# A change to a kernel

A Trainium2 kernel in raw Bass. Each change is traced through the code before it is run; then its result is given, and at the end why.

## The inputs

From the reference program:

~~~python
D_MODEL = 1024
BATCH = 1
SEQ = 2048
DEPTH = 1
DEC_BATCH = 1
DEC_SEQ = 64
PAST_LEN = 512
CHUNK = 64
D_MIX = D_MODEL
D_SSD = D_MIX // 2
P_SSD = 64
H_SSD = D_SSD // P_SSD
G_SSD = 2
HG_SSD = H_SSD // G_SSD
N_STATE = 64
CONV_W = 4
D_CONV = D_SSD + 2 * G_SSD * N_STATE
D_ATT = D_MIX - D_SSD
HD_ATT = 64
H_ATT = D_ATT // HD_ATT
Q_BLOCK = 128
D_IN = D_SSD + D_CONV + H_SSD + 3 * D_ATT + H_ATT
N_EGROUPS = 4
EXPERTS_PER_GROUP = 4
N_EXPERTS = N_EGROUPS * EXPERTS_PER_GROUP
TOP_K = 2
D_EXPERT = D_MODEL // 2
MOE_BLOCK = 256
EPS = 1e-6
NEG_BIG = -1e30
kernel_name = 'hymba_ssd_fox_hmoe_stream_step'
~~~

The reference program's inputs, by name, type and shape:

~~~text
x_prompt: float32 [1, 2048, 1024]
x_sample: float32 [1, 64, 1024]
c_prompt: float32 [1, 1024]
c_sample: float32 [1, 1024]
cache_k: float32 [1, 1, 512, 8, 64]
cache_v: float32 [1, 1, 512, 8, 64]
cache_logf: float32 [1, 1, 512, 8]
state_conv: float32 [1, 1, 3, 768]
state_ssm: float32 [1, 1, 8, 64, 64]
norm1_w: float32 [1, 1024]
w_ada: float32 [1, 1024, 6144]
b_ada: float32 [1, 6144]
w_in: float32 [1, 1024, 2832]
conv_w: float32 [1, 4, 768]
conv_b: float32 [1, 768]
dt_bias: float32 [1, 8]
a_log: float32 [1, 8]
d_skip: float32 [1, 8]
ssd_norm_w: float32 [1, 512]
f_bias: float32 [1, 8]
attn_norm_w: float32 [1, 512]
w_out: float32 [1, 1024, 1024]
norm2_w: float32 [1, 1024]
w_rg: float32 [1, 1024, 4]
b_rg: float32 [1, 4]
w_re: float32 [1, 4, 1024, 4]
b_re: float32 [1, 4, 4]
w_gate: float32 [1, 16, 1024, 512]
w_up: float32 [1, 16, 1024, 512]
w_down: float32 [1, 16, 512, 1024]
final_norm_w: float32 [1024]
w_ada_f: float32 [1024, 2048]
b_ada_f: float32 [2048]
~~~

## The kernel

This version passes the check below. Parts that the changes do not touch are left out, as marked.

~~~python
from contextlib import ExitStack
import concourse.bass as bass
from concourse import mybir
F32 = mybir.dt.float32
F32R = mybir.dt.float32r
I32 = mybir.dt.int32
U32 = mybir.dt.uint32
ACT = mybir.ActivationFunctionType
ALU = mybir.AluOpType
AX = mybir.AxisListType
P = 128
D = 1024
KD = D // P
SEQ = 2048
DEC = 64
PAST = 512
NT_P = SEQ // P
NT = NT_P + 1
NT_K = NT + PAST // P
TP = NT * P
TK = NT_K * P
H = 8
HD = 64
NST = 64
DS = 512
# ... lines 26 to 28 left out
CA = DS + DC
C_DT = CA
C_Q = C_DT + H
C_F = C_Q + 3 * DS
WA = CA + 2 * H
WB = 3 * DS
NE = 16
NG = 4
FE = 512
# ... lines 38 to 44 left out
def stage_semaphores(nc, ctx, prefix):
# ... lines 46 to 50 left out
    def sem(name):
        handles.append(nc.alloc_semaphore(prefix + name))
        return handles[-1]
# ... lines 54 to 80 left out
        sb = lambda n, s, d=F32: ctx.enter_context(nc.sbuf_tensor(n, s, d))
# ... lines 82 to 88 left out
        sem = stage_semaphores(nc, ctx, "m_")
# ... lines 90 to 94 left out
        ps = [ctx.enter_context(nc.psum_tensor(f"mod_ps{i}", [P, 512], F32)) for i in range(3)]
        wsrc = a["w_ada"][0].rearrange("(k p) n -> p k n", p=P)
        wfsrc = a["w_ada_f"].rearrange("(k p) n -> p k n", p=P)
        row = lambda x: x.rearrange("(j p) -> j p", p=P)
        block = ctx.enter_context(nc.Block())
        load, round_hi, take_lo, split = load_split_weights(ctx, nc, sem, "wa", chunks, w_hi, w_lo, WA)
# ... lines 101 to 190 left out
    loaded = [sem(f"stage_loaded{s}") for s in range(2)]
# ... lines 192 to 194 left out
    def load(sp):
        for k in range(KD):
            if k >= 2:
                sp.wait_ge(split, k - 1)
            for lo, hi, src in chunks[k]:
                sp.dma_start(stage[:, k % 2, lo:hi], src).then_inc(loaded[k % 2], 16)
# ... lines 201 to 213 left out
def ssd_weights(nc, ctx, a):
    chunks = [[(0, CA + H, a["w_in"][0][k * P:(k + 1) * P, 0:CA + H]),
               (CA + H, WA, a["w_in"][0][k * P:(k + 1) * P, C_F:C_F + H])] for k in range(KD)]
    return chunks, [ctx.enter_context(nc.sbuf_tensor(n, [P, KD, WA], F32R)) for n in ("wa_hi", "wa_lo")]
def ssd_branch(nc, c, a, weights):
    GW = WA // 3
    with ExitStack() as ctx:
        sb = lambda n, s, d=F32: ctx.enter_context(nc.sbuf_tensor(n, s, d))
        sem = stage_semaphores(nc, ctx, "a_")
# ... lines 223 to 241 left out
        pb = lambda n, w: ctx.enter_context(nc.psum_tensor(n, [P, w], F32))
        p_h, p_zx, p_xs, p_s, p_y = pb("p_h", 1024), pb("p_zx", 1536), pb("p_xs", 512), pb("p_s", 512), pb("p_y", 512)
# ... lines 244 to 323 left out
        def _(pe):
# ... lines 325 to 394 left out
            def ssm_out(tiles):
                pe.wait_ge(st_ready, tiles + 1)
                pe.wait_ge(y_ready, tiles + 1)
                for g in range(2):
                    for j in range(2):
                        at = (2 * g + j) * P
# ... lines 401 to 418 left out
        def _(act):
# ... lines 420 to 484 left out
            def ssm_out(n):
# ... lines 486 to 488 left out
                for g in range(2):
                    cols = slice(g * NST, (g + 1) * NST)
# ... lines 491 to 519 left out
        def _(dve):
# ... lines 521 to 540 left out
            def step(i, nxt=True, front=True, back=True, group=0):
                if nxt and not back:
                    mean_square(i)
                if back:
# ... lines 545 to 549 left out
                    for t in range(CW):
                        for q in range(NC):
                            w = c.vcol[:, V_CW + NC * t + q:V_CW + NC * t + q + 1]
                            src = xraw[:, q, t:t + P]
# ... lines 554 to 589 left out
                if back:
# ... lines 591 to 603 left out
                    for g in range(2):
                        rows = slice(g * NST, (g + 1) * NST)
# ... lines 606 to 608 left out
                    for g in range(2):
                        rows = slice(g * NST, (g + 1) * NST)
# ... lines 611 to 615 left out
                    for g in range(2):
                        rows = slice(g * NST, (g + 1) * NST)
# ... lines 618 to 620 left out
                if front:
# ... lines 622 to 643 left out
                    rows = slice(0, P)
                    if isinstance(i, int) and i == LAST:
                        dve.memset(dt[DEC:P, :], 0.0)
                        dve.memset(dA[DEC:P, :], 0.0)
                        rows = slice(0, DEC)
# ... lines 649 to 667 left out
            for g in range(2):
                rows = slice(g * NST, (g + 1) * NST)
# ... lines 670 to 673 left out
def qkv_weights(nc, ctx, a):
    chunks = [[(0, WB, a["w_in"][0][k * P:(k + 1) * P, C_Q:C_Q + WB])] for k in range(KD)]
    return chunks, [ctx.enter_context(nc.sbuf_tensor(n, [P, KD, WB], F32R)) for n in ("wb_hi", "wb_lo")]
def forget_sums(nc, c, a, chunks, w_hi, w_lo):
    with ExitStack() as ctx:
        sb = lambda n, s, d=F32: ctx.enter_context(nc.sbuf_tensor("f_" + n, s, d))
        sem = stage_semaphores(nc, ctx, "f_")
        ones, F = sb("ones", [H, TK]), sb("sum", [H, TK])
        hi, lo = sb("hi", [H, TK], F32R), sb("lo", [H, TK], F32R)
        cl, clt = sb("cl", [P, PAST // P, H]), sb("clt", [H, PAST])
        ps = ctx.enter_context(nc.psum_tensor("f_ps", [P, PAST], F32))
        ps_f = ctx.enter_context(nc.psum_tensor("f_psf", [P, NT_K * H], F32))
        cl_loaded, cl_T, ones_set, cl_out, scanned, neg_ready, hi_ready, lo_ready, f_T, stored = map(sem, (
            "cl_loaded", "cl_T", "ones_set", "cl_out", "scanned", "neg_ready", "hi_ready", "lo_ready", "f_T", "stored"))
        block = ctx.enter_context(nc.Block())
        load, round_hi, take_lo, split = load_split_weights(ctx, nc, sem, "wb", chunks, w_hi, w_lo, WB)
# ... lines 690 to 712 left out
        def _(dve):
# ... lines 714 to 717 left out
            dve.tensor_tensor_scan(F[:, 0:SEQ], ones[:, 0:SEQ], c.logf_t[:, 0:SEQ], 0.0, ALU.mult, ALU.add).then_inc(scanned, 1)
            dve.wait_ge(cl_out, 1)
            dve.tensor_tensor_scan(F[:, TP:TK], ones[:, TP:TK], clt[:], 0.0, ALU.mult, ALU.add).then_inc(scanned, 1)
            dve.wait_ge(scanned, 2)
            dve.tensor_tensor_scan(F[:, SEQ:TP], ones[:, SEQ:TP], c.logf_t[:, SEQ:TP], F[:, TK - 1:TK], ALU.mult, ALU.add).then_inc(scanned, 1)
# ... lines 723 to 731 left out
def qkv_projection(nc, c, a, weights):
    N2 = 2 * P
    with ExitStack() as ctx:
        sb = lambda n, s, d=F32: ctx.enter_context(nc.sbuf_tensor("b_" + n, s, d))
        sem = stage_semaphores(nc, ctx, "b_")
# ... lines 737 to 747 left out
        NCH = SEQ // N2
        src_k = lambda t, n=2: a["cache_k"][0, 0, t * P:(t + n) * P].rearrange("(t p) h d -> p t (h d)", p=P)
        @block.sync
        def _(sp):
            def load_h(n, s, first=False, tiles=2):
                if not first:
                    sp.wait_ge(v_done, n * 2 - 2)
                for dst, src in ((h_hi, c.h_hi), (h_lo, c.h_lo)):
                    sp.dma_start(dst[:, s, 0:tiles].bitcast(F32).rearrange("p t k m -> p t (k m)"),
                                 src[bass.ds(n * 2, tiles)].rearrange("t p d -> p t d")).then_inc(h_loaded[s], 16)
            def store(n, tiles=2, cache=None):
                tok = bass.ds(n * N2, tiles * P) if cache is None else slice(TP + cache * P, TP + cache * P + N2)
                w = tiles * P
                qrows = lambda t: t.rearrange("(j p) t -> p j t", p=P)
                sp.wait_ge(lo_ready, n * 1 + 1)
                for t, dq, dk in ((qk_hi, c.q_hi, c.k_hi), (qk_lo, c.q_lo, c.k_lo)):
                    if cache is None:
                        sp.dma_start(qrows(dq)[:, :, tok], t[:, 0:4, 0:w].bitcast(F32)).then_inc(qk_stored, 16)
                    sp.dma_start(qrows(dk)[:, :, tok], t[:, 4:8, 0:w].bitcast(F32)).then_inc(qk_stored, 16 if cache is None else 32)
                if cache is None:
                    sp.wait_ge(v_out, n * 2 + 2)
                    if tiles == 2:
                        kd = a["k_prompt"][0, 0, tok].rearrange("(t p) h d -> p t (h d)", p=P)
                        vd = a["v_prompt"][0, 0, tok].rearrange("(t p) h d -> p t (h d)", p=P)
                        ks, vs = k_rows[:], v[:]
                    else:
                        kd, vd = (a[x][0, 0].rearrange("p h d -> p (h d)") for x in ("k_sample", "v_sample"))
                        ks, vs = k_rows[0:DEC, 0], v[0:DEC, 0]
                    sp.dma_start(vd, vs).then_inc(rows_stored, 16)
                    sp.dma_start(c.v[bass.ds(n * 2, tiles)].rearrange("t p d -> p t d"), v[:, 0:tiles]).then_inc(rows_stored, 16)
                    sp.wait_ge(k_out, n * 1 + 1)
                    sp.dma_start(kd, ks).then_inc(rows_stored, 16)
# ... lines 780 to 788 left out
            store(NCH, tiles=1)
            for m in range(2):
                if m:
                    sp.wait_ge(kT_done, NCH + 1 + m)
                else:
                    sp.wait_ge(rows_stored, 48 * (NCH + 1))
                sp.dma_start(k_rows[:], src_k(2 * m)).then_inc(cache_loaded, 16)
                store(NCH + 1 + m, cache=2 * m)
            sp.wait_ge(qk_stored, 64 * (NCH + 3))
            sp.wait_ge(rows_stored, 48 * (NCH + 1))
        @block.tensor
        def _(pe):
            def chunk(n, s, loaded, first=False):
                pe.wait_ge(h_loaded[s], loaded)
                for j in range(8):
                    if not first or j >= 4:
                        pe.wait_ge(col_out, n * 8 + j - 3)
                    cols = slice(j * P, (j + 1) * P)
                    for k in range(KD):
                        last = product3(pe, banks[j % 4][:, 0:N2].rearrange("p (t m) -> p t m", m=P), w_hi[:, k, cols], w_lo[:, k, cols],
# ... lines 809 to 820 left out
                for t in range(2):
                    for j in range(4):
                        last = pe.transpose(banks[6 + t][:, j * P:(j + 1) * P], qk[:, 4 + j, t * P:(t + 1) * P], c.ident[:])
                last.then_inc(kT_done, 1)
            chunk(0, 0, 32, first=True)
            chunk(1, 1, 32)
            with pe.Fori(1, NCH // 2) as m:
                for s in range(2):
                    chunk(m * 2 + s, s, m * 32 + 32)
            chunk(NCH, 0, 32 * (NCH // 2 + 1))
            for m in range(2):
                n = NCH + 1 + m
                pe.wait_ge(cache_loaded, 16 * (m + 1))
                pe.wait_ge(k_out, n)
                for t in range(2):
                    for j in range(4):
                        last = pe.transpose(banks[6 + t][:, j * P:(j + 1) * P], k_rows[:, t, j * P:(j + 1) * P], c.ident[:])
                last.then_inc(kT_done, 1)
        @block.scalar
        def _(act):
            def round_qk(n, first=False, cache=False):
# ... lines 842 to 847 left out
                act.activation(qk_hi[:], qk[:], ACT.Copy).then_inc(hi_ready, 1)
            def chunk(n, first=False):
                for j in range(8):
# ... lines 851 to 854 left out
                    act.activation(qk[:, j, :], banks[j % 4][:, 0:N2], ACT.Copy, scale=HD ** -0.5 if j < 4 else 1.0).then_inc(col_out, 1)
                for t in range(2):
# ... lines 857 to 859 left out
                    act.activation(v[:, t, :], banks[4 + t][:], ACT.Copy).then_inc(v_out, 1)
                round_qk(n, first)
                act.wait_ge(kT_done, n * 1 + 1)
                for t in range(2):
                    last = act.activation(k_rows[:, t, :], banks[6 + t][:], ACT.Copy)
                last.then_inc(k_out, 1)
            chunk(0, first=True)
            with act.Fori(1, NCH + 1) as n:
                chunk(n)
            for m in range(2):
                n = NCH + 1 + m
                act.wait_ge(kT_done, n + 1)
                act.wait_ge(lo_ready, n)
                for t in range(2):
                    last = act.activation(qk[:, 4:8, t * P:(t + 1) * P], banks[6 + t][:].rearrange("p (j m) -> p j m", m=P), ACT.Copy)
                last.then_inc(k_out, 1)
                round_qk(n, cache=True)
        @block.vector
        def _(dve):
            def chunk(n):
                dve.wait_ge(hi_ready, n * 1 + 1)
                dve.tensor_tensor(qk_lo[:], qk[:], qk_hi[:].bitcast(F32), ALU.subtract).then_inc(lo_ready, 1)
            with dve.Fori(0, NCH + 3) as n:
                chunk(n)
# ... lines 884 to 1147 stand in the diff
    with ExitStack() as ctx:
        sb = lambda n, s, d=F32: ctx.enter_context(nc.sbuf_tensor("d_" + n, s, d))
        sem = stage_semaphores(nc, ctx, "d_")
        w_hi, w_lo = sb("w_hi", [P, KD, D], F32R), sb("w_lo", [P, KD, D], F32R)
        wr = sb("wr", [P, KD, R])
        mix, mixn, junk = sb("mix", [P, D]), sb("mixn", [P, D]), sb("junk", [P, D])
        st = sb("st", [P, 12])
        m32 = sb("m32", [P, KD, P])
        m_hi, m_lo = sb("m_hi", [P, 2, KD, P], F32R), sb("m_lo", [P, 2, KD, P], F32R)
        rows = sb("rows", [P, 2, 3, D])
        x, x2, h2 = sb("x", [P, 2, D]), sb("x2", [P, D]), sb("h2", [P, D])
        hT, lgT = sb("hT", [P, KD, P]), sb("lgT", [R, P])
        p_m = ctx.enter_context(nc.psum_tensor("d_pm", [P, 1024], F32))
        p_o = ctx.enter_context(nc.psum_tensor("d_po", [P, 1024], F32))
        p_t = ctx.enter_context(nc.psum_tensor("d_pt", [P, 1024], F32))
        p_l = ctx.enter_context(nc.psum_tensor("d_pl", [P, 512], F32))
        p_lt = ctx.enter_context(nc.psum_tensor("d_plt", [P, 512], F32))
        (mix_loaded, small_loaded, ssq, ms, ln, rs, mixn_ready, mT_done, m32_act, m32_dve, hi_ready, lo_ready, prod_done,
         gated, x2_ready, x2_stored, ssq2, ms2, ln2, rs2, h2_scaled, h2_ready, h2_stored, hT_done, hT_act, hT_dve, lg_done, lg_out,
# ... lines 1167 to 1171 left out
        chunks = [[(0, D, a["w_out"][0][k * P:(k + 1) * P, :])] for k in range(KD)]
        block = ctx.enter_context(nc.Block())
        load, round_hi, take_lo, split = load_split_weights(ctx, nc, sem, "wd", chunks, w_hi, w_lo, D)
        LAST = NT - 1
        def steps(step):
            def run(eng):
                for t in range(-2, 4):
                    step(t, t % 2, t // 2)
                with eng.Fori(2, (NT - 3) // 2) as m:
# ... lines 1181 to 1187 left out
        def wait(eng, s, n):
            if not (isinstance(n, int) and n <= 0):
                eng.wait_ge(s, n)
        @block.sync
        def _(sp):
            def load_mix(i):
                wait(sp, mixn_ready, i)
                sp.dma_start(mix[:], c.mix[bass.ds(i, 1)].rearrange("o p d -> (o p) d")).then_inc(mix_loaded, 16)
            def load_x(i, s):
# ... lines 1197 to 1200 left out
                else:
                    sp.dma_start(x[:, s], a["x_prompt"][0, bass.ds(i * P, P), :]).then_inc(x_loaded[s], 16)
            def step(t, s, pair):
# ... lines 1204 to 1209 left out
                if is_tile(t - 1):
                    sp.wait_ge(x2_ready, t)
                    sp.dma_start(c.x2[bass.ds(t * 1 - 1, 1)].rearrange("o p d -> (o p) d"), x2[:]).then_inc(x2_stored, 16)
                    sp.wait_ge(h2_ready, t)
                    sp.dma_start(c.h2[bass.ds(t * P - P, P), :], h2[:]).then_inc(h2_stored, 16)
            load_mix(0)
            load(sp)
# ... lines 1217 to 1220 left out
            for g in range(2):
                for r, m in enumerate((M_G1, M_SC2, M_SH2)):
                    sp.dma_start(rows[:, g, r, :], mod_row(c, g, m)).then_inc(small_loaded, 16)
            steps(step)(sp)
# ... lines 1225 to 1227 left out
        def _(pe):
            def turn(i):
# ... lines 1230 to 1232 left out
                for k in range(KD):
                    last = pe.transpose(p_m[:, k * P:(k + 1) * P], mixn[:, k * P:(k + 1) * P], c.ident[:])
                last.then_inc(mT_done, 1)
            def product(i, s, half):
                wait(pe, gated, i * 2 - 1 + half)
                cols = slice(half * 512, (half + 1) * 512)
                for k in range(KD):
                    if half == 0 and k % 4 == 0:
# ... lines 1241 to 1257 left out
            def turn_logits(i):
                pe.wait_ge(lg_out, i + 1)
                wait(pe, lg_ready, i)
                pe.sem_inc(lg_turning, 1)
                pe.transpose(p_lt[:, 0:R], lgT[:], c.ident[0:R, 0:R]).then_inc(lgT_done, 1)
# ... lines 1263 to 1280 left out
        def _(act):
# ... lines 1282 to 1284 left out
            def root2(i):
# ... lines 1286 to 1288 left out
                act.activation(st[:, 11:12], st[:, 10:11], ACT.Exp, scale=-0.5).then_inc(rs2, 1)
# ... lines 1290 to 1295 left out
            def round_m(i, s):
                wait(act, prod_done, i * 2 - 2)
                act.wait_ge(m32_act, i + 1)
                act.activation(m_hi[:, s, 0:4, :], m32[:, 0:4, :], ACT.Copy).then_inc(hi_ready, 1)
                act.wait_ge(m32_dve, i + 1)
                act.activation(m_hi[:, s, 4:8, :], m32[:, 4:8, :], ACT.Copy).then_inc(hi_ready, 1)
            def scale(i):
                act.wait_ge(mix_loaded, i * 16 + 16)
                for half in range(2):
                    cols = slice(half * DS, (half + 1) * DS)
# ... lines 1306 to 1310 left out
                act.activation(st[:, 6:8], st[:, 4:6], ACT.Exp, scale=-0.5).then_inc(rs, 1)
# ... lines 1312 to 1334 left out
        def _(dve):
# ... lines 1336 to 1353 left out
            def normalize(i):
# ... lines 1355 to 1358 left out
                for half in range(2):
                    cols = slice(half * DS, (half + 1) * DS)
                    last = dve.tensor_scalar(mixn[:, cols], mix[:, cols], st[:, 6 + half:7 + half], None, ALU.mult)
                last.then_inc(mixn_ready, 1)
            def residual(i, s, pair):
                group = 1 if isinstance(i, int) and i == LAST else 0
                wait(dve, x2_stored, i * 16)
                for half in range(2):
                    cols = slice(half * 512, (half + 1) * 512)
# ... lines 1368 to 1399 left out
        sb = lambda n, k, f, d: ctx.enter_context(nc.sbuf_tensor("x_" + n, [P, k, f], d))
# ... lines 1401 to 1405 left out
def routing(nc, c, a, weights):
    BIG = 1e30
    with ExitStack() as ctx:
        sb = lambda n, s, d=F32: ctx.enter_context(nc.sbuf_tensor("r_" + n, s, d))
        sem = stage_semaphores(nc, ctx, "r_")
# ... lines 1411 to 1415 left out
        base, slot = sb("base", [P, NT + 1, NE]), sb("slot", [P, NT, NE])
# ... lines 1417 to 1426 left out
        col = lambda s: v[:, s, :]
# ... lines 1428 to 1553 left out
def experts(nc, c, a, weights):
    KF = FE // P
    with ExitStack() as ctx:
        sb = lambda n, s, d=F32: ctx.enter_context(nc.sbuf_tensor("x_" + n, s, d))
        sem = stage_semaphores(nc, ctx, "e_")
        (raw_g, g_hi, g_lo, _, _), (raw_u, u_hi, u_lo, _, _), (raw_d, d_hi, d_lo, _, _) = weights.gate, weights.up, weights.down
        tok, to, rows = sb("tok", [P, 2], I32), sb("to", [P, 2], I32), sb("rows", [P, D])
# ... lines 1561 to 1564 left out
        ps = lambda n, w: ctx.enter_context(nc.psum_tensor("x_" + n, [P, w], F32))
        p_g, p_u, p_x, p_m, p_d = ps("pg", FE), ps("pu", FE), ps("px", D), ps("pm", FE), ps("pd", D)
# ... lines 1567 to 1588 left out
        def _(sp):
            def load(e):
                for raw, src, n, loaded, split in ((raw_g, a["w_gate"][0], KD, g_loaded, g_split),
                                                   (raw_u, a["w_up"][0], KD, u_loaded, u_split),
                                                   (raw_d, a["w_down"][0], KF, d_loaded, d_split)):
                    w = src[bass.ds(e, 1)].rearrange("o (k p) f -> p (o k) f", p=P)
                    for q in range(2):
                        ks = slice(q * n // 2, (q + 1) * n // 2)
                        sp.wait_ge(split, e * 2 - 1 + q)
                        sp.dma_start(raw[:, ks, :], w[:, ks, :]).then_inc(loaded[q], 16)
# ... lines 1599 to 1801 left out
        sb = lambda n, s, d=F32: ctx.enter_context(nc.sbuf_tensor("z_" + n, s, d))
        sem = stage_semaphores(nc, ctx, "z_")
        rows = sb("rows", [P, 2, 3, D])
# ... lines 1805 to 1811 left out
        y_loaded, x2_loaded, stored = ([sem(f"{w}{s}") for s in range(2)] for w in ("y_loaded", "x2_loaded", "stored"))
# ... lines 1813 to 1819 left out
            def load(i, s):
                n = DEC if isinstance(i, int) and i == LAST else P
                sp.wait_ge(y_weighed, i + 1)
                for k, y in enumerate((y1, y2)):
                    sp.dma_start(y[0:n, s, :], c.y_tok[bass.ds(i * P + k * TP, n), :]).then_inc(y_loaded[s], 16)
                sp.wait_ge(x3_ready, i + 1)
                sp.dma_start(x2[:, s, :], c.x2[bass.ds(i, 1)].rearrange("o p d -> (o p) d")).then_inc(x2_loaded[s], 16)
# ... lines 1827 to 1835 left out
            def add(i, s, count):
                pool.wait_ge(y_gated, i + 1)
                pool.wait_ge(x2_loaded[s], count * 16)
                pool.wait_ge(scaled, i + 1)
                pool.tensor_tensor(x3[:, s, :], t[:, s, :], x2[:, s, :], ALU.add).then_inc(x3_ready, 1)
            def store(i, s):
                pool.wait_ge(out_ready, i + 1)
                pool.sem_inc(store_go, 1)
                if isinstance(i, int) and i == LAST:
                    pool.dma_start(a["y_sample"][0], out[0:DEC, s, :]).then_inc(stored[s], 16)
                else:
                    pool.dma_start(a["y_prompt"][0, bass.ds(i * P, P), :], out[:, s, :]).then_inc(stored[s], 16)
# ... lines 1848 to 1922 left out
        sb = lambda n, s, d=F32: ctx.enter_context(nc.sbuf_tensor(n, s, d))
        dram = lambda n, s, d=F32: nc.dram_tensor(n, s, d).ap()
        c.ident, c.ones, c.zeros = sb("ident", [P, P]), sb("ones", [P, P]), sb("zeros", [P, P])
# ... lines 1926 to 1937 left out
        c.mix = dram("mix", [NT, P, D])
        c.f_k = dram("f_k", [H, 2, TK])
        c.q_hi, c.q_lo = dram("q_hi", [DS, TP]), dram("q_lo", [DS, TP])
        c.k_hi, c.k_lo = dram("k_hi", [DS, TK]), dram("k_lo", [DS, TK])
        c.v = dram("v", [NT, P, DS])
        c.neg_f = sb("neg_f", [P, H, NT_K])
# ... lines 1944 to 1991 left out
~~~

## The check

Each version is built for the chip and then run in the instruction-level simulator with its race detector on. The run must end, and the outputs must be finite and agree with the reference within bounds. A version can fail by a data race, a semaphore race, a deadlock, NaN or inf, wrong values, a read of memory that it has not written, or a refusal by the build. The simulator fills memory that was never written with NaN and refuses most reads of bytes that still belong to an earlier tile.

## Change 1, to the kernel above

~~~diff
--- before.py
+++ after.py
@@ -884,264 +884,311 @@
 def attention(nc, c, a):
     KR = HD + 2
     ROW = 96
-    VW = HD + 2
-    RING = 4
+    RING = 8
+    NPS = 3
     chunks = [[(q, 0, q + 1, q) for q in range(4 * n, 4 * n + 4)] for n in range(NT_P // 4)]
     chunks.append([(NT_P, SEQ, 1 + PAST // P, 0)])
-    units, pieces, items, rounds = [], [], [], []
-    for s in range(2):
+    units, pieces, items, rounds, steps = [], [], [], [], []
+    for h in range(H):
         for ch in chunks:
             ci = len(rounds)
-            us = []
-            for (tile, k0, n, diag) in ch:
-                ps = []
-                for h0 in range(0, n, 4):
-                    ps.append(len(pieces))
-                    pieces.append(dict(unit=len(units), x=len(ps) - 1, h0=h0, nk=min(4, n - h0)))
-                us.append(len(units))
-                units.append(dict(s=s, tile=tile, k0=k0, n=n, diag=diag, pieces=ps, chunk=ci, j=len(us) - 1))
+            first_unit, first_piece, first_step, first_item = len(units), len(pieces), len(steps), len(items)
+            for tile, k0, n, diag in ch:
+                ps = range(len(pieces), len(pieces) + (n + 3) // 4)
+                for x in ps:
+                    at = 4 * (x - ps[0])
+                    pieces.append(dict(unit=len(units), slot=x - ps[0], at=at, nk=min(4, n - at), last=x == ps[-1]))
+                units.append(dict(h=h, tile=tile, k0=k0, diag=diag, pieces=ps))
             nk = max(n for _, _, n, _ in ch)
-            its = []
             for kb in range(nk):
                 j0 = next(j for j, (_, _, n, _) in enumerate(ch) if kb < n)
                 diag = next((j for j, (_, _, _, d) in enumerate(ch) if d == kb), None)
-                its.append(len(items))
-                items.append(dict(kb=kb, j0=j0, diag=diag, s=s, chunk=ci, k0=ch[0][1], first=kb == 0, last=kb == nk - 1))
-            rounds.append(dict(s=s, units=us, items=its, n=len(ch), tile0=ch[0][0]))
-    NU, NP, NI, NCH = len(units), len(pieces), len(items), len(rounds)
-    NPS = 3
-    assert NP % 2 == 0 and NI % NPS == 0 and NCH % 2 == 0
-    def schedule(piece_lag, row_lag, finish_lag):
-        events = [(i + 0.5, "item", i) for i in range(NI)]
-        for ci, r in enumerate(rounds):
-            begin, length = (rounds[ci - 1]["items"][0], rounds[ci - 1]["items"][-1] + 1) if ci else (-4, 0)
-            length -= begin
-            todo = [x for u in r["units"] for x in units[u]["pieces"]]
-            for n, x in enumerate(todo):
-                events.append((begin + 0.6 * n * length / len(todo) + piece_lag, "piece", x))
-            events.append((begin + 0.6 * length + row_lag, "row", ci))
-            events.append((r["items"][-1] + 1 + finish_lag, "finish", ci))
-        return [(what, n) for _, what, n in sorted(events, key=lambda e: e[0])]
+                items.append(dict(kb=kb, j0=j0, diag=diag, h=h, chunk=ci, key=ch[0][1] // P + kb, last=kb == nk - 1))
+            steps += [range(i, min(i + 2, len(items))) for i in range(first_item, len(items), 2)]
+            rounds.append(dict(h=h, n=len(ch), tile0=ch[0][0], units=range(first_unit, len(units)), pieces=range(first_piece, len(pieces)),
+                               items=range(first_item, len(items)), steps=range(first_step, len(steps))))
+    NC_H = len(chunks)
+    ROW_LEAD, PIECE_LEAD, FINISH_LAG = 3, 2, 2
+    row_at = {}
+    for ci, r in enumerate(rounds):
+        row_at.setdefault(max(r["steps"][0] - ROW_LEAD, -1), []).append(ci)
+    finish_at = {}
+    for ci, r in enumerate(rounds):
+        finish_at.setdefault(r["steps"][-1] + FINISH_LAG, []).append(ci)
+    piece_at = {}
+    todo = list(range(len(pieces)))
+    due = [max(r["steps"][0] - ROW_LEAD - PIECE_LEAD, -1) for r in rounds]
+    chunk_of = [ci for ci, r in enumerate(rounds) for _ in r["pieces"]]
+    for t in range(len(steps) - 1, -1, -1):
+        width = sum(rounds[items[i]["chunk"]]["n"] - items[i]["j0"] for i in steps[t])
+        room = 2 if width > 4 else 1
+        mine = []
+        while todo and len(mine) < room and due[chunk_of[todo[-1]]] >= t:
+            mine.insert(0, todo.pop())
+        piece_at[t] = mine
+    piece_at[-1] = todo
+    def program():
+        rows_given = 0
+        for t in range(-1, len(steps) + FINISH_LAG):
+            for x in piece_at.get(t, ()):
+                if t < 0 and x == rounds[0]["pieces"][-1] + 1:
+                    yield "row", 0
+                    rows_given = 1
+                    for i in steps[0]:
+                        yield "scores", i
+                while rows_given < chunk_of[x] - 1:
+                    yield "row", rows_given
+                    rows_given += 1
+                yield "piece", x
+            for ci in row_at.get(t, ()):
+                if ci == rows_given:
+                    yield "row", ci
+                    rows_given += 1
+            for i in steps[t + 1] if 0 <= t < len(steps) - 1 else ():
+                yield "scores", i
+            for ci in finish_at.get(t, ()):
+                yield "finish", ci
+            for i in steps[t] if 0 <= t < len(steps) else ():
+                yield "times_v", i
     with ExitStack() as ctx:
         sb = lambda n, s, d=F32: ctx.enter_context(nc.sbuf_tensor("c_" + n, s, d))
         sem = stage_semaphores(nc, ctx, "c_")
         q1, q2 = sb("q1", [P, 2, TP], F32R), sb("q2", [P, 2, TP], F32R)
         k1, k2 = sb("k1", [P, 2, TK], F32R), sb("k2", [P, 2, TK], F32R)
         km = sb("km", [KR, 2, TK], F32R)
-        vv, nf = sb("vv", [P, 2, NT_K, VW]), sb("nf", [P, 2, NT_K])
-        pr = sb("pr", [P, RING, 512])
-        mx, nm = sb("mx", [P, NU, 4]), sb("nm", [P, NU], F32R)
-        dg = sb("dg", [P, 4, P], F32R)
+        vv = sb("vv", [P, 2, NT_K, HD])
+        pr, acc = sb("pr", [P, RING, 512]), sb("acc", [P, 2, 512])
+        mx, nm = sb("mx", [P, 2, 4]), sb("nm", [P, 2, 4], F32R)
+        dg = sb("dg", [P, 2, 4, P], F32R)
         ident_r, ones_r = sb("ident_r", [P, P], F32R), sb("ones_r", [P, P], F32R)
         neg_qk_r, neg_ts_r = sb("neg_qk_r", [P, P], F32R), sb("neg_ts_r", [P, P], F32R)
+        fold = sb("fold", [P, HD])
         ot, rinv, orow = sb("ot", [P, 512]), sb("rinv", [P, 4, 1]), sb("orow", [P, 2, NT, HD])
         p_m = [ctx.enter_context(nc.psum_tensor(f"c_pm{i}", [P, 512], F32)) for i in range(2)]
         p_s = [ctx.enter_context(nc.psum_tensor(f"c_ps{i}", [P, 512], F32)) for i in range(NPS)]
         p_o = [ctx.enter_context(nc.psum_tensor(f"c_po{i}", [P, 512], F32)) for i in range(2)]
         p_x = ctx.enter_context(nc.psum_tensor("c_px", [P, 512], F32))
-        loaded = [sem("loaded0"), sem("loaded1")]
+        SUMS = 4 * HD
+        loaded, narrow_loaded = [sem("loaded0"), sem("loaded1")], sem("narrow_loaded")
         stored = [sem("stored0"), sem("stored1")]
-        (consts_set, masks_ready, nf_ready, m_done, mx_done, nm_ready, dg_ready, row_done, row_ready, s_done, exp_done, pv_done,
+        (consts_set, masks_ready, fold_ready, m_done, mx_done, nm_ready, dg_ready, row_done, row_ready, s_done, exp_done, pv_done, acc_done,
          ot_out, or_T, rinv_ready, o_ready) = map(sem, (
-            "consts_set", "masks_ready", "nf_ready", "m_done", "mx_done", "nm_ready", "dg_ready", "row_done", "row_ready", "s_done",
-            "exp_done", "pv_done", "ot_out", "or_T", "rinv_ready", "o_ready"))
-        per = {id(x): n for x, n in ((m_done, NP), (mx_done, NP), (nm_ready, NU), (dg_ready, NCH), (row_done, NCH), (row_ready, NCH),
-                                     (s_done, NI), (exp_done, NI), (pv_done, NI), (ot_out, NCH), (or_T, NCH), (rinv_ready, NCH),
-                                     (o_ready, NCH), (nf_ready, 2))}
-        def wait(eng, s, m, n):
-            eng.wait_ge(s, m * per[id(s)] + (per[id(s)] + n + 1))
-        def start(eng, *sems):
-            for s in sems:
-                eng.sem_inc(s, per[id(s)])
+            "consts_set", "masks_ready", "fold_ready", "m_done", "mx_done", "nm_ready", "dg_ready", "row_done", "row_ready", "s_done",
+            "exp_done", "pv_done", "acc_done", "ot_out", "or_T", "rinv_ready", "o_ready"))
+        def wait(eng, s, n):
+            if n >= 0:
+                eng.wait_ge(s, n + 1)
         block = ctx.enter_context(nc.Block())
-        N_LOADS = 9
-        last_item = {s: max(i for i, it in enumerate(items) if it["s"] == s) for s in range(2)}
-        last_chunk = {s: max(i for i, r in enumerate(rounds) if r["s"] == s) for s in range(2)}
+        N_LOADS = 10
+        NARROW = 4 * P
+        last_item = [max(i for i, it in enumerate(items) if it["h"] == h) for h in range(H)]
         def columns(it):
             return slice(it["j0"] * P, rounds[it["chunk"]]["n"] * P)
-        def key_tile(it):
-            return it["k0"] // P + it["kb"]
         @block.sync
         def _(sp):
-            def load(m, s):
-                rows = bass.ds(m * (2 * HD) + s * HD, HD)
-                head = bass.ds(m * 2 + s, 1)
-                raw = lambda t: t.bitcast(F32)
-                for dst, src in ((raw(q2[0:HD, s]), c.q_hi[rows]),
-                                 (raw(km[0:HD, s]), c.k_hi[rows]), (raw(km[HD:, s]), c.f_k[head].rearrange("o r t -> (o r) t")),
-                                 (raw(q1[0:HD, s]), c.q_hi[rows]), (raw(q1[HD:P, s]), c.q_lo[rows]),
-                                 (raw(k1[0:HD, s]), c.k_hi[rows]), (raw(k1[HD:P, s]), c.k_hi[rows]), (raw(k2[0:HD, s]), c.k_lo[rows]),
-                                 (vv[:, s, 0:NT, 0:HD], c.v[:, :, rows].rearrange("t p d -> p t d"))):
-                    sp.dma_start(dst, src).then_inc(loaded[s], 16)
-                sp.dma_start(vv[:, s, NT:, 0:HD], a["cache_v"][0, 0, :, head].rearrange("(t p) o d -> p t (o d)", p=P)).then_inc(loaded[s], 16)
-            def store(m, s):
-                wait(sp, o_ready, m, last_chunk[s])
-                col = bass.ds(m * (2 * HD) + (DS + s * HD), HD)
-                sp.dma_start(c.mix[:, :, col].rearrange("t p d -> p t d"), orow[:, s]).then_inc(stored[s], 16)
-            load(0, 0)
-            load(0, 1)
+            raw = lambda t: t.bitcast(F32)
+            def load(h, q, k, tiles, done, past=True):
+                s = h % 2
+                rows = slice(h * HD, (h + 1) * HD)
+                for dst, src in ((raw(q2[0:HD, s, q]), c.q_hi[rows, q]),
+                                 (raw(km[0:HD, s, k]), c.k_hi[rows, k]), (raw(km[HD:, s, k]), c.f_k[h][:, k]),
+                                 (raw(q1[0:HD, s, q]), c.q_hi[rows, q]), (raw(q1[HD:P, s, q]), c.q_lo[rows, q]),
+                                 (raw(k1[0:HD, s, k]), c.k_hi[rows, k]), (raw(k1[HD:P, s, k]), c.k_hi[rows, k]),
+                                 (raw(k2[0:HD, s, k]), c.k_lo[rows, k]),
+                                 (vv[:, s, tiles, :], c.v[tiles, :, rows].rearrange("t p d -> p t d"))):
+                    sp.dma_start(dst, src).then_inc(done, 16)
+                if past:
+                    sp.dma_start(vv[:, s, NT:, :], a["cache_v"][0, 0, :, h].rearrange("(t p) d -> p t d", p=P)).then_inc(done, 16)
+            def store(h):
+                s = h % 2
+                wait(sp, o_ready, h * NC_H + NC_H - 1)
+                sp.dma_start(c.mix[:, :, DS + h * HD:DS + (h + 1) * HD].rearrange("t p d -> p t d"), orow[:, s]).then_inc(stored[s], 16)
+            load(0, slice(0, NARROW), slice(0, NARROW), slice(0, 4), narrow_loaded, past=False)
+            load(0, slice(NARROW, TP), slice(NARROW, TK), slice(4, NT), loaded[0])
+            load(1, slice(0, TP), slice(0, TK), slice(0, NT), loaded[1])
+            for h in range(H):
+                if h + 2 < H:
+                    wait(sp, pv_done, last_item[h])
+                    load(h + 2, slice(0, TP), slice(0, TK), slice(0, NT), loaded[h % 2])
+                store(h)
             for s in range(2):
-                sp.sem_inc(stored[s], 16)
-            with sp.Fori(0, H // 2 - 1) as m:
-                for s in range(2):
-                    wait(sp, pv_done, m, last_item[s])
-                    load(m + 1, s)
-                    store(m, s)
-            for s in range(2):
-                store(H // 2 - 1, s)
-            for s in range(2):
-                sp.wait_ge(stored[s], 16 * (H // 2 + 1))
+                sp.wait_ge(stored[s], 16 * (H // 2))
         @block.gpsimd
         def _(pool):
-            start(pool, nf_ready)
             pool.memset(q2[HD:, :, :].bitcast(F32), 0.0).then_inc(consts_set, 1)
             pool.memset(k2[HD:, :, :].bitcast(F32), 0.0).then_inc(consts_set, 1)
             pool.wait_ge(consts_set, 2)
             pool.memset(q2[HD:HD + 2, :, :].bitcast(F32), 1.0).then_inc(consts_set, 1)
             pool.memset(k2[ROW:ROW + 1, :, :].bitcast(F32), 1.0).then_inc(consts_set, 1)
             pool.wait_ge(consts_set, 4)
-            pool.memset(vv[:, :, :, HD:], 1.0)
             pool.memset(ones_r[:].bitcast(F32), 1.0).then_inc(consts_set, 1)
-            with pool.Fori(0, H // 2) as m:
-                for s in range(2):
-                    wait(pool, exp_done, m, last_item[s] - NI)
-                    pool.tensor_copy(nf[:, s, :], c.neg_f[:, bass.ds(m * 2 + s, 1), :].rearrange("p o t -> p (o t)")).then_inc(nf_ready, 1)
+            for i, it in enumerate(items):
+                cols = columns(it)
+                ci = it["chunk"]
+                wait(pool, exp_done, i)
+                if it["kb"] == 0:
+                    wait(pool, or_T, ci - 2)
+                    pool.tensor_copy(acc[:, ci % 2, cols], pr[:, i % RING, cols]).then_inc(acc_done, 1)
+                else:
+                    wait(pool, acc_done, i - 1)
+                    pool.tensor_tensor(acc[:, ci % 2, cols], acc[:, ci % 2, cols], pr[:, i % RING, cols], ALU.add).then_inc(acc_done, 1)
         @block.tensor
         def _(pe):
-            start(pe, m_done, row_done, s_done, pv_done, or_T)
-            def piece(m, x):
+            started = set()
+            def piece(x):
                 pc = pieces[x]
                 u = units[pc["unit"]]
-                s = u["s"]
-                if u["chunk"] % (NCH // 2) == 0 and u["j"] == 0 and pc["x"] == 0:
-                    pe.wait_ge(loaded[s], m * (16 * (N_LOADS + 1)) + 16 * (N_LOADS + 1))
-                wait(pe, mx_done, m, x - 2)
-                d = u["diag"] - pc["h0"]
-                w = pc["nk"]
-                kc = slice(u["k0"] + pc["h0"] * P, u["k0"] + (pc["h0"] + w) * P)
+                h, s, d, w = u["h"], u["h"] % 2, u["diag"] - pc["at"], pc["nk"]
+                if (h, "first") not in started:
+                    started.add((h, "first"))
+                    if h == 0:
+                        pe.wait_ge(narrow_loaded, 16 * (N_LOADS - 1))
+                    else:
+                        pe.wait_ge(loaded[s], 16 * N_LOADS * (h // 2 + 1))
+                if h == 0 and u["tile"] >= 4 and "rest" not in started:
+                    started.add("rest")
+                    pe.wait_ge(loaded[0], 16 * N_LOADS)
+                wait(pe, mx_done, x - 2)
+                kc = slice(u["k0"] + pc["at"] * P, u["k0"] + (pc["at"] + w) * P)
                 masked = 0 <= d < w
                 last = pe.matmul(p_m[x % 2][:, 0:w * P], q2[0:KR, s, u["tile"] * P:(u["tile"] + 1) * P], km[:, s, kc], start=True, stop=not masked)
                 if masked:
                     last = pe.matmul(p_m[x % 2][:, d * P:(d + 1) * P], ident_r[:], neg_qk_r[:], start=False, stop=True)
                 last.then_inc(m_done, 1)
-            def scores(m, i):
+            emptied = [None, -1]
+            def p_x_free():
+                if emptied[0] is not None:
+                    wait(pe, *emptied)
+            def row(ci):
+                w = rounds[ci]["n"] * P
+                wait(pe, dg_ready, ci)
+                p_x_free()
+                emptied[:] = [row_ready, ci]
+                pe.matmul(p_x[:, 0:w], ones_r[:], dg[:, ci % 2].rearrange("p j t -> p (j t)")[:, 0:w], start=True, stop=True).then_inc(row_done, 1)
+            def scores(i):
                 it = items[i]
-                s = it["s"]
-                kc = slice(key_tile(it) * P, key_tile(it) * P + P)
+                s = it["h"] % 2
+                kc = slice(it["key"] * P, it["key"] * P + P)
                 cols = columns(it)
                 q0 = rounds[it["chunk"]]["tile0"] * P
                 qc = slice(q0 + cols.start, q0 + cols.stop)
-                wait(pe, exp_done, m, i - NPS)
+                wait(pe, exp_done, i - NPS)
                 out = p_s[i % NPS]
                 pe.matmul(out[:, cols], k1[:, s, kc], q1[:, s, qc], start=True, stop=False)
                 if it["diag"] is not None:
                     d = it["diag"]
                     pe.matmul(out[:, d * P:(d + 1) * P], ident_r[:], neg_ts_r[:], start=False, stop=False)
-                if it["first"]:
-                    wait(pe, row_ready, m, it["chunk"])
+                if it["kb"] == 0:
+                    wait(pe, row_ready, it["chunk"])
                 pe.matmul(out[:, cols], k2[0:ROW + 1, s, kc], q2[0:ROW + 1, s, qc], start=False, stop=True).then_inc(s_done, 1)
-            def times_v(m, i):
+            def times_v(i):
                 it = items[i]
                 cols = columns(it)
-                if it["first"]:
-                    wait(pe, ot_out, m, it["chunk"] - 2)
-                wait(pe, exp_done, m, i)
-                pe.matmul(p_o[it["chunk"] % 2][0:VW, cols], vv[:, it["s"], key_tile(it), :], pr[:, i % RING, cols],
-                          start=it["first"], stop=it["last"]).then_inc(pv_done, 1)
-            def round_(m):
-                ahead, row_of = 0, -1
-                emptied = (o_ready, -1)
-                for what, n in schedule(0.0, 1.0, 1.3):
-                    if what == "piece":
-                        piece(m, n)
-                    elif what == "row":
-                        w = rounds[n]["n"] * P
-                        wait(pe, dg_ready, m, n)
-                        wait(pe, emptied[0], m, emptied[1])
-                        emptied = (row_ready, n)
-                        row_of = n
-                        pe.matmul(p_x[:, 0:w], ones_r[:], dg[:].rearrange("p j t -> p (j t)")[:, 0:w], start=True, stop=True).then_inc(row_done, 1)
-                    elif what == "item":
-                        while ahead < min(n + 3, NI) and items[ahead]["chunk"] <= row_of:
-                            scores(m, ahead)
-                            ahead += 1
-                        times_v(m, n)
-                    elif what == "finish":
-                        wait(pe, ot_out, m, n)
-                        wait(pe, emptied[0], m, emptied[1])
-                        emptied = (o_ready, n)
-                        for j in range(rounds[n]["n"]):
-                            last = pe.transpose(p_x[:, j * P:j * P + VW], ot[0:VW, j * P:(j + 1) * P], c.ident[0:VW, 0:VW])
-                        last.then_inc(or_T, 1)
+                ci, half = it["chunk"], it["kb"] % 2
+                if it["kb"] == 0:
+                    wait(pe, ot_out, ci - 2)
+                wait(pe, exp_done, i)
+                pe.matmul(p_o[ci % 2][half * HD:(half + 1) * HD, cols], vv[:, it["h"] % 2, it["key"], :], pr[:, i % RING, cols],
+                          start=it["kb"] < 2, stop=it["last"] or i + 1 == rounds[ci]["items"][-1]).then_inc(pv_done, 1)
+            def finish(ci):
+                r = rounds[ci]
+                wait(pe, ot_out, ci)
+                wait(pe, acc_done, r["items"][-1])
+                p_x_free()
+                emptied[:] = [o_ready, ci]
+                for j in range(r["n"]):
+                    k = HD if r["tile0"] + j == 0 else P
+                    cols = slice(j * P, (j + 1) * P)
+                    pe.matmul(p_x[:, j * HD:(j + 1) * HD], ot[0:k, cols], fold[0:k, :], start=True, stop=True)
+                    last = pe.matmul(p_x[:, SUMS + j:SUMS + j + 1], acc[:, ci % 2, cols], c.ones[:, 0:1], start=True, stop=True)
+                last.then_inc(or_T, 1)
             pe.wait_ge(consts_set, 5)
             pe.wait_ge(masks_ready, 1)
-            with pe.Fori(0, H // 2) as m:
-                round_(m)
+            pe.wait_ge(fold_ready, 1)
+            for what, n in program():
+                if what == "piece":
+                    piece(n)
+                elif what == "row":
+                    row(n)
+                elif what == "scores":
+                    scores(n)
+                elif what == "finish":
+                    finish(n)
+                elif what == "times_v":
+                    times_v(n)
         @block.scalar
         def _(act):
-            start(act, exp_done, ot_out)
             load_functions(nc, act, LN_EXP)
             act.activation(ident_r[:], c.ident[:], ACT.Copy)
             act.activation(neg_ts_r[:], c.neg_ts[:], ACT.Copy)
             act.activation(neg_qk_r[:], c.neg_qk[:], ACT.Copy).then_inc(masks_ready, 1)
-            with act.Fori(0, H // 2) as m:
-                for what, n in schedule(0.0, 1.0, 0.3):
-                    if what == "item":
-                        it = items[n]
-                        cols = columns(it)
-                        if it["first"] and it["chunk"] % (NCH // 2) == 0:
-                            wait(act, nf_ready, m, it["s"])
-                        wait(act, s_done, m, n)
-                        wait(act, pv_done, m, n - RING)
-                        kt = key_tile(it)
-                        act.activation(pr[:, n % RING, cols], p_s[n % NPS][:, cols], ACT.Exp, bias=nf[:, it["s"], kt:kt + 1]).then_inc(exp_done, 1)
-                    elif what == "finish":
-                        wait(act, pv_done, m, rounds[n]["items"][-1])
-                        wait(act, or_T, m, n - 1)
-                        w = rounds[n]["n"] * P
-                        act.activation(ot[0:VW, 0:w], p_o[n % 2][0:VW, 0:w], ACT.Copy).then_inc(ot_out, 1)
+            for what, n in program():
+                if what == "scores":
+                    it = items[n]
+                    cols = columns(it)
+                    wait(act, s_done, n)
+                    wait(act, pv_done, n - RING)
+                    wait(act, acc_done, n - RING)
+                    act.activation(pr[:, n % RING, cols], p_s[n % NPS][:, cols], ACT.Exp,
+                                   bias=c.neg_f[:, it["h"], it["key"]:it["key"] + 1]).then_inc(exp_done, 1)
+                elif what == "times_v" and items[n]["last"]:
+                    ci = items[n]["chunk"]
+                    w = rounds[ci]["n"] * P
+                    wait(act, pv_done, n)
+                    wait(act, or_T, ci - 1)
+                    if rounds[ci]["tile0"] == 0:
+                        act.activation(ot[0:HD, 0:w], p_o[ci % 2][0:HD, 0:w], ACT.Copy)
+                        act.activation(ot[HD:, P:w], p_o[ci % 2][HD:, P:w], ACT.Copy).then_inc(ot_out, 1)
+                    else:
+                        act.activation(ot[:, 0:w], p_o[ci % 2][:, 0:w], ACT.Copy).then_inc(ot_out, 1)
         @block.vector
         def _(dve):
-            start(dve, mx_done, nm_ready, dg_ready, row_ready, rinv_ready, o_ready)
-            with dve.Fori(0, H // 2) as m:
-                for what, n in schedule(0.1, 0.9, 1.6):
-                    if what == "piece":
-                        pc = pieces[n]
-                        u = units[pc["unit"]]
-                        many = len(u["pieces"]) > 1
-                        unit = pc["unit"]
-                        wait(dve, m_done, m, n)
-                        dve.tensor_reduce(mx[:, unit, pc["x"]:pc["x"] + 1] if many else nm[:, unit:unit + 1], p_m[n % 2][:, 0:pc["nk"] * P],
-                                          AX.X, ALU.max, negate=not many).then_inc(mx_done, 1)
-                        if n == u["pieces"][-1]:
-                            if many:
-                                wait(dve, mx_done, m, n)
-                                dve.tensor_reduce(nm[:, unit:unit + 1], mx[:, unit, 0:len(u["pieces"])], AX.X, ALU.max, negate=True).then_inc(nm_ready, 1)
-                            else:
-                                wait(dve, mx_done, m, n)
-                                dve.sem_inc(nm_ready, 1)
-                    elif what == "row":
-                        r = rounds[n]
-                        k, u0 = r["n"], r["units"][0]
-                        w = k * P
-                        q0 = r["tile0"] * P
-                        wait(dve, nm_ready, m, r["units"][-1])
-                        wait(dve, row_done, m, n - 1)
-                        dve.tensor_tensor(dg[:, 0:k, :], c.ident[:].unsqueeze(1).to_broadcast([P, k, P]),
-                                          nm[:, u0:u0 + k].bitcast(F32).unsqueeze(2).to_broadcast([P, k, P]), ALU.mult).then_inc(dg_ready, 1)
-                        wait(dve, row_done, m, n)
-                        dve.tensor_copy(q2[ROW:ROW + 1, r["s"], q0:q0 + w], p_x[ROW:ROW + 1, 0:w]).then_inc(row_ready, 1)
-                    elif what == "finish":
-                        r = rounds[n]
-                        k = r["n"]
-                        out = p_x[:, 0:k * P].rearrange("p (j t) -> p j t", t=P)
-                        wait(dve, or_T, m, n)
-                        dve.reciprocal(rinv[:, 0:k, :], out[:, :, HD:HD + 1]).then_inc(rinv_ready, 1)
-                        wait(dve, rinv_ready, m, n)
-                        if n in (0, NCH // 2):
-                            dve.wait_ge(stored[r["s"]], m * 16 + 16)
-                        dve.tensor_tensor(orow[:, r["s"], r["tile0"]:r["tile0"] + k, :], out[:, :, 0:HD],
-                                          rinv[:, 0:k, :].to_broadcast([P, k, HD]), ALU.mult).then_inc(o_ready, 1)
+            dve.tensor_tensor(fold[:], c.ident[:, 0:HD], c.ident[:, HD:], ALU.add).then_inc(fold_ready, 1)
+            def reduce(x):
+                pc = pieces[x]
+                u = pc["unit"]
+                ci = chunk_of[x]
+                j = u - rounds[ci]["units"][0]
+                many = len(units[u]["pieces"])
+                wait(dve, m_done, x)
+                if j == 0 and pc["slot"] == 0:
+                    wait(dve, dg_ready, ci - 2)
+                src = p_m[x % 2][:, 0:pc["nk"] * P]
+                if many == 1:
+                    dve.tensor_reduce(nm[:, ci % 2, j:j + 1], src, AX.X, ALU.max, negate=True).then_inc(mx_done, 1)
+                else:
+                    dve.tensor_reduce(mx[:, u % 2, pc["slot"]:pc["slot"] + 1], src, AX.X, ALU.max).then_inc(mx_done, 1)
+                if pc["last"]:
+                    if many > 1:
+                        wait(dve, mx_done, x)
+                        dve.tensor_reduce(nm[:, ci % 2, j:j + 1], mx[:, u % 2, 0:many], AX.X, ALU.max, negate=True).then_inc(nm_ready, 1)
+                    else:
+                        wait(dve, mx_done, x)
+                        dve.sem_inc(nm_ready, 1)
+                if x == rounds[ci]["pieces"][-1]:
+                    k = rounds[ci]["n"]
+                    wait(dve, nm_ready, u)
+                    wait(dve, row_done, ci - 2)
+                    dve.tensor_tensor(dg[:, ci % 2, 0:k, :], c.ident[:].unsqueeze(1).to_broadcast([P, k, P]),
+                                      nm[:, ci % 2, 0:k].bitcast(F32).unsqueeze(2).to_broadcast([P, k, P]), ALU.mult).then_inc(dg_ready, 1)
+            for what, n in program():
+                if what == "piece":
+                    reduce(n)
+                elif what == "row":
+                    r = rounds[n]
+                    w, q0 = r["n"] * P, r["tile0"] * P
+                    wait(dve, row_done, n)
+                    dve.tensor_copy(q2[ROW:ROW + 1, r["h"] % 2, q0:q0 + w], p_x[ROW:ROW + 1, 0:w]).then_inc(row_ready, 1)
+                elif what == "finish":
+                    r = rounds[n]
+                    k, s = r["n"], r["h"] % 2
+                    wait(dve, or_T, n)
+                    dve.reciprocal(rinv[:, 0:k, :], p_x[:, SUMS:SUMS + k].unsqueeze(2)).then_inc(rinv_ready, 1)
+                    wait(dve, rinv_ready, n)
+                    if n % NC_H == 0 and r["h"] >= 2:
+                        dve.wait_ge(stored[s], 16 * (r["h"] // 2))
+                    dve.tensor_tensor(orow[:, s, r["tile0"]:r["tile0"] + k, :], p_x[:, 0:k * HD].rearrange("p (j d) -> p j d", d=HD),
+                                      rinv[:, 0:k, :].to_broadcast([P, k, HD]), ALU.mult).then_inc(o_ready, 1)
 def mod_row(c, group, m):
     return c.mod_dram[group * 64 + m:group * 64 + m + 8, :].rearrange("(o j) p -> o (j p)", o=1).broadcast_to([P, D])
 def output_projection(nc, c, a):
~~~

### Trace

1. Hunk order.
- Constants: `RING` 4→8, `VW` removed, `NPS = 3` moved up.
- Tables: units, pieces, items and rounds become global over 8 heads. New `steps` (pairs of items), `due`, `piece_at`, `row_at`, `finish_at` and `program()`.
- Buffers: `vv` loses its ones columns, `nf` goes, and `acc`, `fold` and two-slot `mx`, `nm`, `dg` appear. PSUM stays at 2+3+2+1 = 8 banks.
- Semaphores: counts are absolute. `narrow_loaded`, `fold_ready` and `acc_done` are new, `nf_ready` goes.
- sync: the load of head 0 is split, and `load(h + 2)` follows `pv_done` of `last_item[h]`.
- gpsimd sums `pr` into `acc`. tensor uses two halves of `p_o` and a folding finish. scalar and vector follow `program()`.

2. Table sizes. The four prompt chunks have n = 1..4, 5..8, 9..12 and 13..16; the decode chunk has n = 5. Pieces per head are 4, 8, 12, 16, 2 = 42, total 336. Items per head are 4, 8, 12, 16, 5 = 45. Steps per head are 2, 4, 6, 8, 3 = 23, total 184. Head 0 has items 0..44, steps 0..22 and pieces 0..41; head 2 starts at piece 84.

3. Halves of `p_o`. `start=it["kb"] < 2` gives one start in partitions 0-63 and one in 64-127. The Trainium skill's PSUM page says a start clears bits only in the quadrants written, so the second start leaves the first half's bits alone. In the first chunk kb=1 begins at column 128, so columns 0:128 of the upper half are not written. `act.activation(ot[HD:, P:w], ...)` and `k = HD if r["tile0"] + j == 0` skip exactly those.

4. Finish. `fold` is [128,64], `ot[0:k, cols]` is the stationary operand, and the output is [128,64]. Sums go to columns 256..259 of `p_x`. Every matmul there starts and nothing accumulates later, so cleared bits cost nothing. `wait(pe, acc_done, r["items"][-1])` covers `acc`.

5. `pr` and `acc`. Exp of item n waits `pv_done` and `acc_done` at n-8, so both readers of the slot are done. `acc` slot ci%2 is reused after `or_T` of ci-2. Adjacent adds wait `acc_done`, which also covers cross-instruction visibility on gpsimd. No gap here.

6. Loads of head 0. Nine narrow loads give 144, matching `16 * (N_LOADS - 1)`. The rest gives `loaded[0]` = 160. Tile ≥ 4 waits for that. Head 1 waits `loaded[1]` ≥ 160, which is issued unconditionally.

7. Does any piece of head h+2 come before the last `times_v` of head h on the tensor queue? The piece waits `loaded[s]` ≥ 160 * (h // 2 + 1); for head 2 that is 320. The second 160 comes only from `load(2, ...)` after `wait(sp, pv_done, last_item[0])`, that is pv_done ≥ 45. `due` bounds only how late a piece may go; nothing in the placement loop bounds how early.

8. Room per step, by offset in a head. Chunk 0 widths are 4+3=7 and 2+1=3: rooms 2,1. Chunk 1: 8,8,7,3: 2,2,2,1. Chunk 2: 2,2,2,2,2,1. Chunk 3: seven 2s and a 1. Decode: widths 2,2,1: 1,1,1. The sum is 3+7+11+15+3 = 39 per head, three short of 42, so placement drifts earlier going backward.

9. Backward placement from head 7, base step 161. Its decode chunk starts at 181, due 176; its chunk 3 starts at 173, due 168. Steps 183..177 take nothing. Step 176 takes 335 and 334. Steps 175..169 take nothing. From 168 down: 168,167 → 330; 166 → 329; 165..163 → 323; 162 → 322; 161 → 320. In head 6: 160..158 → 317; 157 → 316; 156..150 → 302; 149 → 301; 148..144 → 291. Due checks there: piece 317 (due 162) lands at 158, pieces 293 and 292 (due 153) at 145 and 144, piece 291 (due 145) at 144. All satisfied, and the lead only grows below, so every lower step is full.

10. Cross-check. Full capacity is 8*39 = 312. Unused are steps 177..183 (2+2+2+1+1+1+1 = 10) and 169..175 (2+2+2+1+2+2+2 = 13). Placed at t ≥ 0: 289. Left for `piece_at[-1]`: 336-289 = 47, pieces 0..46.

11. Pieces placed at t ≤ 22 number 47+39 = 86, which is 0..85. Step 22 has room 1 and holds piece 85; step 21 has room 1 and holds piece 84. Piece 84 is head 2's first piece.

12. Prefix before that point. At t=-1, piece 4 triggers row 0 and scores 0,1; piece 24 row 1; piece 40 row 2; piece 42 row 3. Rows wait on dg and on the previous emptying of `p_x`, and vector walks the same sequence, so this proceeds. Middle trip t=3: pieces, scores of step 4, finish 0 (ot_out from step 1 already possible), times_v of step 3. Exp of n=8 needs pv_done and acc_done of item 0, both earlier. Nothing stops before t=21.

13. t=21 on tensor. `program()` yields pieces before scores and times_v of that step. Completed times_v cover steps 0..20, items 0..41, so pv_done reaches 42. Item 44 belongs to step 22, later in the same queue. Piece 84 executes `pe.wait_ge(loaded[0], 320)` with `loaded[0]` at 160. Sync stands at pv_done ≥ 45. Neither can move: a cycle tensor → sync → tensor, independent of timing.

14. Other heads. Pieces placed by the end of head h number 86+39h against head h+2's start at 84+42h; only h=0 crosses, by two pieces. That one crossing suffices.

15. Remaining places. `mx` two slots are written and read on vector in order with `mx_done` waits; `nm` and `dg` reuse waits on `dg_ready` and `row_done` of ci-2; `orow` reuse waits on `stored`. No earlier fault is visible in them. The forecast is a hang that is certain on every schedule, at head 2's first piece.

Verdict before the run: it deadlocks (chance of passing: 5 in 100).

### Result

The version deadlocked.

~~~text
DeadlockException: Deadlock detected!
simulate(): machine quiescent with 5 timeline(s) still parked — deadlock:
  Core 0: PE waits for SP, SP waits for PE.
  The program has branches, so an instruction said to be still to come may never run.
  Core 0: PE is stuck at I-5451 (EventSemaphore, just before kernel.py:1054): c_loaded0 (Sem101) is 160 and must be >= 320. SP I-3775 (DMACopy, kernel.py:999) would add 16, but SP is stuck at it; 29 more instructions would add to it.
  Core 0: SP is stuck at I-3775 (DMACopy, kernel.py:999): c_pv_done (Sem117) is 42 and must be >= 45. PE I-5469 (Matmult, kernel.py:1091) would add 1, but comes 14 instructions after I-5451, where PE is stuck; 317 more instructions would add to it.
  Core 0: DVE is stuck at I-10150 (EventSemaphore, just before kernel.py:1158): c_m_done (Sem109) is 84 and must be >= 85. PE I-5453 (Matmult, kernel.py:1056) would add 1, but comes 2 instructions after I-5451, where PE is stuck; 251 more instructions would add to it.
  Core 0: PL is stuck at I-3998 (EventSemaphore, just before kernel.py:1034): c_exp_done (Sem116) is 44 and must be >= 45. ACT I-8468 (Activation, kernel.py:1132) would add 1, but comes 1 instruction after I-8467, where ACT is stuck; 315 more instructions would add to it.
  Core 0: ACT is stuck at I-8467 (EventSemaphore, just before kernel.py:1132): c_s_done (Sem115) is 44 and must be >= 45. PE I-5456 (Matmult, kernel.py:1083) would add 1, but comes 4 instructions after I-5451, where PE is stuck; 315 more instructions would add to it.
~~~

## Trying a fix

Steps 7, 11 and 13: PE's wait at kernel.py:1054 is piece 84's, `loaded[0]` at 160 of 320; SP's is `pv_done` at 42 of 45. DVE, PL and ACT trail PE. `piece_at` lacks a lower bound: `due` bounds only lateness. Placement must supply one per head.

~~~diff
--- before.py
+++ after.py
@@ -919,4 +919,5 @@
     todo = list(range(len(pieces)))
     due = [max(r["steps"][0] - ROW_LEAD - PIECE_LEAD, -1) for r in rounds]
+    earliest = [rounds[(r["h"] - 1) * NC_H - 1]["steps"][-1] + 1 if r["h"] >= 2 else -1 for r in rounds]
     chunk_of = [ci for ci, r in enumerate(rounds) for _ in r["pieces"]]
     for t in range(len(steps) - 1, -1, -1):
@@ -924,5 +925,5 @@
         room = 2 if width > 4 else 1
         mine = []
-        while todo and len(mine) < room and due[chunk_of[todo[-1]]] >= t:
+        while todo and due[chunk_of[todo[-1]]] >= t and (len(mine) < room or earliest[chunk_of[todo[-1]]] >= t):
             mine.insert(0, todo.pop())
         piece_at[t] = mine
~~~

At step 23 the bound overrides `room`: pieces 84 to 87 go there, after `times_v` of item 44, so `pv_done` reaches 45 and head 2 loads. Steps 0 to 22 then hold pieces 45 to 83, all within `due`, and step -1 keeps 45. Later heads already meet the bound. Four pieces share two `p_m` slots, but `mx_done` paces them. The remaining risk is a race or wrong value beyond the old stop. Chance of passing: 85 in 100.

The patched version passed the check.

The run passed, which confirms that the cycle at head 2's first piece is gone and that no second fault lay behind it in the simulator; the patched version was not run on a chip. The patch cures the fault: `earliest` guards every head from 2 on. It gives up placing pieces 84 and 85 before head 0's last `times_v`, and lets step 23 exceed its `room`.

## Why change 1 failed

The deciding rule comes from the code: a wait cannot end when its increment sits behind another wait whose own increment follows the first on the same engine. Before the change, PE's `pe.Fori` kept each round's pieces in its own trip, so the next pair's pieces followed all of this pair's `times_v`. The flat `program()` dropped that order. A chip would hang as well, by the same code and in-order streams (not run).

The trace in hindsight. The trace's forecast of a hang was right. Steps 7 to 13 decided it, and the recount agrees with their numbers. Step 14's count also holds: head 1 reaches 125 against 126, so only head 0 crosses. The list in step 12 stops short: piece 46 is the first of chunk 6 (head 1's second), so it also gives row 4 at t = -1, which blocks nothing. The result settles the drift in step 9, which was carried down from heads 7 and 6 without listing every lower step. The deadlocked run does not test steps 3 to 5 beyond the stop; the patched version keeps those lines and passed.

To carry over. When a static schedule hoists work that waits for a load into a reused buffer, sum its capacity per period against the work, and check that no hoisted wait precedes, on the same engine, the increment that releases its buffer.
